# A change to a kernel

A Trainium2 kernel in Tile. Each change is traced through the code before it is run; then its result is given, and at the end why.

## The inputs

From the reference program:

~~~python
D_MODEL = 1024
BATCH = 1
SEQ = 256
DEPTH = 2
N_A_LAYERS = (DEPTH + 1) // 2
N_B_LAYERS = DEPTH - N_A_LAYERS
HEAD_DIM = 64
MEM_HEADS = 4
MEM_WIDTH = MEM_HEADS * HEAD_DIM
PRIMARY_WIDTH = D_MODEL - MEM_WIDTH
B_HEADS = PRIMARY_WIDTH // HEAD_DIM
CONV_CH = PRIMARY_WIDTH
CONV_WIDTH = 31
D_FF = 256 * ((8 * D_MODEL // 3 + 255) // 256)
MOBA_BLOCK = 256
MOBA_TOPK = 3
Q_CHUNK = 16
ROPE_THETA = 500000.0
ROPE_DIM = HEAD_DIM // 4
EPS = 1e-6
kernel_name = 'conformer_conv_moba_yoco_hybrid'
_drawn_inputs = setup_inputs
def setup_inputs(seed: int = 0) -> dict:
    key = jax.random.key(seed)
    it = iter(jax.random.split(key, 64))
    def w(shape, fan_in):
        return jax.random.normal(next(it), shape, jnp.float32) * fan_in ** -0.5
    def gain(shape):
        return 1.0 + 0.01 * jax.random.normal(next(it), shape, jnp.float32)
    def bias(shape):
        return 0.01 * jax.random.normal(next(it), shape, jnp.float32)
    x = jax.random.normal(next(it), (BATCH, SEQ, D_MODEL), jnp.float32)
    mem = jax.random.normal(next(it), (BATCH, 256, D_MODEL), jnp.float32)
    offsets = jax.random.randint(next(it), (BATCH, 1), 0, 8192, dtype=jnp.int32)
    positions = (offsets + jnp.arange(SEQ, dtype=jnp.int32)[None, :]).astype(jnp.int32)
    return {
        'x': x, 'mem': mem, 'positions': positions,
        'ffn1_norm_g': gain((DEPTH, D_MODEL)),
        'ffn1_w_gate': w((DEPTH, D_MODEL, D_FF), D_MODEL),
        'ffn1_w_up': w((DEPTH, D_MODEL, D_FF), D_MODEL),
        'ffn1_w_down': w((DEPTH, D_FF, D_MODEL), D_FF),
        'mix_norm_g': gain((DEPTH, D_MODEL)),
        'mem_norm_g': gain((DEPTH, D_MODEL)),
        'w_mem_kv': w((DEPTH, D_MODEL, 2 * MEM_WIDTH), D_MODEL),
        'mem_q_norm_g': gain((DEPTH, HEAD_DIM)),
        'mem_k_norm_g': gain((DEPTH, HEAD_DIM)),
        'w_o': w((DEPTH, PRIMARY_WIDTH + MEM_WIDTH, D_MODEL), PRIMARY_WIDTH + MEM_WIDTH),
        'ffn2_norm_g': gain((DEPTH, D_MODEL)),
        'ffn2_w_gate': w((DEPTH, D_MODEL, D_FF), D_MODEL),
        'ffn2_w_up': w((DEPTH, D_MODEL, D_FF), D_MODEL),
        'ffn2_w_down': w((DEPTH, D_FF, D_MODEL), D_FF),
        'a_w_in': w((N_A_LAYERS, D_MODEL, 2 * CONV_CH + MEM_WIDTH), D_MODEL),
        'a_dw_kernel': w((N_A_LAYERS, CONV_WIDTH, 1, CONV_CH), CONV_WIDTH),
        'a_dw_bias': bias((N_A_LAYERS, CONV_CH)),
        'a_ln_g': gain((N_A_LAYERS, CONV_CH)),
        'a_ln_b': bias((N_A_LAYERS, CONV_CH)),
        'kv_norm_g': gain((D_MODEL,)),
        'w_kv': w((D_MODEL, 2 * PRIMARY_WIDTH), D_MODEL),
        'k_norm_g': gain((HEAD_DIM,)),
        'b_w_in': w((N_B_LAYERS, D_MODEL, PRIMARY_WIDTH + MEM_WIDTH), D_MODEL),
        'b_q_norm_g': gain((N_B_LAYERS, HEAD_DIM)),
    }
def setup_inputs(seed=0):
    import zlib
    import numpy as np
    out = dict(_drawn_inputs(seed))
    spreads = {}
    factors = {'ffn1_norm_g': 8.0,
     'mix_norm_g': 8.0,
     'mem_norm_g': 8.0,
     'mem_q_norm_g': 8.0,
     'mem_k_norm_g': 8.0,
     'ffn2_norm_g': 8.0,
     'a_dw_bias': 35.936,
     'a_ln_g': 64.0,
     'a_ln_b': 64.0,
     'kv_norm_g': 34.272,
     'k_norm_g': 35.813,
     'b_q_norm_g': 38.359}
    for name, (base, spread) in spreads.items():
        noise = np.random.default_rng([zlib.crc32(name.encode()), seed]).standard_normal(out[name].shape)
        drawn = base * np.exp(spread * noise) if base else spread * noise
        out[name] = __import__('jax').numpy.asarray(drawn.astype(out[name].dtype))
    for name, factor in factors.items():
        out[name] = (out[name] * factor).astype(out[name].dtype)
    return out
~~~

## The kernel

This version passes the check below.

~~~python
from contextlib import ExitStack
import numpy as np
import concourse.bass as bass
import concourse.tile as tile
from concourse import mybir
from concourse._compat import with_exitstack
F32 = mybir.dt.float32
F32R = mybir.dt.float32r
BF16 = mybir.dt.bfloat16
I32 = mybir.dt.int32
AF = mybir.ActivationFunctionType
ALU = mybir.AluOpType
AX = mybir.AxisListType
P = 128
DM = 1024
KD = DM // P
SEQ = 256
NT = SEQ // P
DFF = 2816
KF = DFF // P
HD = 64
MEM_HEADS = 4
MW = MEM_HEADS * HD
PW = DM - MW
BH = PW // HD
NPAIR = BH // 2
CC = PW // P
TAPS = 31
PAD = TAPS - 1
ROT = 16
HALF = ROT // 2
EPS = 1e-6
SCALE = HD ** -0.5
CH = 2048
HC = 1024
NEG = -1e30
SPLIT_CHUNKS = 2
DVE_TAPS = (12, 31, 0, 31, 16, 4)
POOL_TAPS = (19, 0, 31, 0, 15, 0)
PE_TAPS = TAPS - DVE_TAPS[-1] - POOL_TAPS[-1]
MEM_AT = 7
LO_POOL = 4
Q_AT = 6
INV_FREQ = [float.fromhex(h) for h in (
    "0x1.0000000000000p+0", "0x1.8d27600000000p-3", "0x1.3411900000000p-5", "0x1.ddee9e0000000p-8",
    "0x1.72ba420000000p-10", "0x1.1f91f00000000p-12", "0x1.be21880000000p-15", "0x1.5a0f4e0000000p-17")]
TWO_PI = 6.283185307179586
PI_1 = 6.28125
PI_2 = 0.0019340515136718750
PI_3 = TWO_PI - PI_1 - PI_2
ROUND = 12582912.0
V_FFN1, V_MIX, V_MEM, V_FFN2, V_KV = 0, 16, 32, 48, 64
V_TAP = 72
V_CB = V_TAP + CC * TAPS
V_LG = V_CB + CC
V_LB = V_LG + CC
NV = V_LB + CC
TAP_PE = V_TAP + CC * TAPS - PE_TAPS
G_MQ, G_MK, G_K, G_Q = 0, 2, 4, 5
NG = 6
C_ID, C_MASK, C_FREQ = 0, P, 2 * P
NCONST = 2 * P + HALF
@with_exitstack
def tile_kernel(ctx: ExitStack, tc: tile.TileContext, w, xT, memT, pos, vec, hg, const, out):
    nc = tc.nc
    cp = ctx.enter_context(tc.tile_pool(name="cp", bufs=1))
    wp = ctx.enter_context(tc.tile_pool(name="wp", bufs=3))
    yp = ctx.enter_context(tc.tile_pool(name="yp", bufs=2))
    tp = ctx.enter_context(tc.tile_pool(name="tp", bufs=2))
    ps = ctx.enter_context(tc.tile_pool(name="ps", bufs=2, space=bass.MemoryType.PSUM))
    cst = cp.tile([P, NCONST], F32, name="cst")
    vt = cp.tile([P, NV], F32, name="vt")
    gt = cp.tile([P, NG * HD], F32, name="gt")
    pt = cp.tile([P, NT], I32, name="pt")
    x = cp.tile([P, KD, SEQ], F32, name="x")
    mT = cp.tile([P, KD, SEQ], F32, name="mT", tag="t8k")
    ident = cst[:, C_ID:C_ID + P]
    nc.scalar.dma_start(vt[:, :V_TAP], vec[:, :V_TAP])
    raw0 = wp.tile([P, CH], F32, name="raw0", tag="raw", bufs=3)
    nc.sync.dma_start(x[:, :2], xT[:, :2])
    nc.sync.dma_start(raw0[:, :HC // 2], w[0][:, :HC // 2])
    nc.sync.dma_start(x[:, 2:4], xT[:, 2:4])
    nc.sync.dma_start(raw0[:, HC // 2:HC], w[0][:, HC // 2:HC])
    nc.sync.dma_start(x[:, 4:6], xT[:, 4:6])
    nc.sync.dma_start(x[:, 6:], xT[:, 6:])
    nc.sync.dma_start(raw0[:, HC:], w[0][:, HC:])
    nc.scalar.dma_start(cst, const)
    onec = cp.tile([P, 1], F32, name="onec")
    nc.vector.memset(onec, 1.0 / DM)
    onel = cp.tile([P, 1], F32, name="onel")
    nc.vector.memset(onel, 1.0 / PW)
    onem = cp.tile([P, P], F32, name="onem")
    nc.vector.memset(onem, 1.0 / PW)
    mhalf = cp.tile([P, 16], F32, name="mhalf")
    nc.vector.memset(mhalf, -0.5)
    state = {"chunk": 0, "half": 0, "raw": None, "order": False, "last": None}
    def behind(i, other):
        tc.add_manual_dep(i.ins, other.ins.name,
                          mybir.DependencyInfo(mybir.DependencyClass.NoSync, mybir.DependencyReason.DATA),
                          reason="issue order")
    def in_order(i):
        if state["order"] and state["last"] is not None:
            behind(i, state["last"])
        state["last"] = i
    def mmul(*a, **k):
        i = nc.tensor.matmul(*a, **k)
        in_order(i)
        return i
    def transp(*a, **k):
        in_order(nc.tensor.transpose(*a, **k))
    def load_chunk(n):
        if n == 0:
            return raw0
        raw = wp.tile([P, CH], F32, name=f"raw{n}", tag="raw", bufs=3)
        if n < 3:
            nc.sync.dma_start(raw[:, :HC], w[n][:, :HC])
            state["sync"] = nc.sync.dma_start(raw[:, HC:], w[n][:, HC:])
        else:
            state["sync"] = nc.sync.dma_start(raw, w[n])
        return raw
    def raw_chunk():
        assert state["half"] == 0
        state["chunk"] += 1
        return load_chunk(state["chunk"] - 1)
    def half_chunk(lo_after=None):
        n, h = state["chunk"], state["half"]
        if h == 0:
            state["raw"] = load_chunk(n)
        raw = state["raw"][:, h * HC:(h + 1) * HC]
        wh = wp.tile([P, HC], F32R, name=f"wh{n}_{h}", tag="wh", bufs=4)
        wl = wp.tile([P, HC], F32R, name=f"wl{n}_{h}", tag="wl", bufs=4)
        q = HC // 2 if n == 0 and h == 0 else HC
        for c in range(0, HC, q):
            s = slice(c, c + q)
            state["act"] = nc.scalar.activation(wh[:, s], raw[:, s], AF.Copy)
            if lo_after is None:
                state["dve"] = nc.vector.tensor_tensor(wl[:, s], raw[:, s], wh[:, s].bitcast(F32), op=ALU.subtract)
        if lo_after is None:
            pass
        else:
            behind(nc.gpsimd.tensor_tensor(wl, raw, wh.bitcast(F32), op=ALU.subtract), lo_after)
        state["chunk"], state["half"] = (n, 1) if h == 0 else (n + 1, 0)
        return wh, wl
    def tiles_of(n_half, n_lo=0, lo_after=None):
        for n in range(n_half):
            wh, wl = half_chunk(lo_after if n < n_lo else None)
            for i in range(8):
                yield wh[:, i * P:(i + 1) * P], wl[:, i * P:(i + 1) * P]
    def mm3(o, wt, yh, yl, k, first, last):
        h, l = wt
        mmul(o, h, yh[:, k], start=first, stop=False)
        mmul(o, h, yl[:, k], start=False, stop=False)
        mmul(o, l, yh[:, k], start=False, stop=last)
    def mm_group(o, y):
        for k, wt in enumerate(tiles_of(1)):
            mm3(o[:, :SEQ], wt, y[0], y[1], k, k == 0, k == KD - 1)
    def mm3_tok(o, wh, wl, yh, yl, t, k, n, first, last):
        s = slice(t * P, (t + 1) * P)
        c = slice(k % 4 * n, (k % 4 + 1) * n)
        mmul(o, yh[:, k, s], wh[:, c], start=first, stop=False)
        mmul(o, yh[:, k, s], wl[:, c], start=False, stop=False)
        mmul(o, yl[:, k, s], wh[:, c], start=False, stop=last)
    def psum(name, tag="mm", bufs=4):
        return ps.tile([P, 512], F32, name=name, tag=tag, bufs=bufs)
    def y_tiles(name):
        return (yp.tile([P, KD, SEQ], F32R, name=name + "h", tag="yh"),
                yp.tile([P, KD, SEQ], F32R, name=name + "l", tag="yl"))
    def y_both(name):
        return y_tiles(name) + (yp.tile([P, KD, SEQ], F32, name=name + "w", tag="yl"),)
    def scaled_split(y, src, k, g):
        if len(y) == 3:
            yh, yl, yw = y
            nc.scalar.activation(yw[:, k], src, AF.Copy, scale=vt[:, g + k:g + k + 1])
            nc.scalar.activation(yh[:, k], yw[:, k], AF.Copy)
            nc.vector.tensor_tensor(yl[:, k], yw[:, k], yh[:, k].bitcast(F32), op=ALU.subtract)
            return
        yh, yl = y
        nc.scalar.activation(yh[:, k], src, AF.Copy, scale=vt[:, g + k:g + k + 1])
        nc.vector.scalar_tensor_tensor(yl[:, k], src, vt[:, g + k:g + k + 1], yh[:, k].bitcast(F32),
                                       op0=ALU.mult, op1=ALU.subtract)
    def square_sum(name, acc, src, first):
        if first:
            nc.scalar.activation(acc, src, AF.Square)
        else:
            sq = tp.tile([P, SEQ], F32, name=name, tag="sq")
            nc.scalar.activation(sq, src, AF.Square)
            nc.gpsimd.tensor_tensor(acc, acc, sq, op=ALU.add)
    def rstd_cols(name, acc):
        pr = psum(name + "p", "aux", 2)
        for i in range(NT):
            mmul(pr[:, i:i + 1], acc[:, i * P:(i + 1) * P], onec, start=True, stop=True)
        v = tp.tile([P, NT], F32, name=name + "v", tag="rv")
        nc.vector.tensor_scalar(v, pr[:, :NT], EPS, None, op0=ALU.add)
        r = tp.tile([P, NT], F32, name=name, tag="rc", bufs=3)
        nc.gpsimd.tensor_tensor(r, v, mhalf[:, :NT], op=ALU.pow)
        return r
    def bcast_rows(name, r):
        pb = psum(name + "p", "aux", 2)
        for i in range(NT):
            transp(pb[:, i * P:(i + 1) * P], r[:, i:i + 1].to_broadcast([P, P]), ident)
        rb = tp.tile([P, SEQ], F32, name=name, tag="rb")
        nc.vector.tensor_copy(rb, pb[:, :SEQ])
        return rb
    def norm_stats(name, acc):
        r = rstd_cols(name + "r", acc)
        return r, bcast_rows(name + "b", r)
    def new_acc(name):
        return tp.tile([P, SEQ], F32, name=name, tag="acc")
    def ffn(name, y, acc, nexts, store=False, both=False, hook=None):
        yh, yl = y
        hh = cp.tile([P, KF, SEQ], F32R, name=name + "hh", tag="hh")
        hl = cp.tile([P, KF, SEQ], F32R, name=name + "hl", tag="hl")
        rb = None
        for j in range(KF):
            if hook and j > 1:
                with tc.issue_after(state["act"].ins), tc.issue_after(state["dve"].ins), \
                        tc.issue_after(state["sync"].ins):
                    hook(j)
            pg, pu = psum(f"{name}g{j}"), psum(f"{name}u{j}")
            for o in (pg, pu):
                mm_group(o, y)
                if acc is None:
                    acc = new_acc(name + "acc0")
                    with tc.issue_after(state["act"].ins):
                        for k in range(KD):
                            square_sum(f"{name}q0{k}", acc, x[:, k], k == 0)
            if rb is None:
                _, rb = norm_stats(name + "n", acc)
            g = tp.tile([P, SEQ], F32, name=f"{name}gs{j}", tag="g")
            nc.vector.tensor_tensor(g, pg[:, :SEQ], rb, op=ALU.mult)
            s = tp.tile([P, SEQ], F32, name=f"{name}s{j}", tag="s")
            nc.scalar.activation(s, g, AF.Silu)
            h = tp.tile([P, SEQ], F32, name=f"{name}h{j}", tag="h")
            nc.vector.tensor_tensor(h, pu[:, :SEQ], s, op=ALU.mult)
            nc.scalar.activation(hh[:, j], h, AF.Copy)
            nc.vector.tensor_tensor(hl[:, j], h, hh[:, j].bitcast(F32), op=ALU.subtract)
        ys = [(y_both if both else y_tiles)(f"{name}y{i}") for i in range(len(nexts))]
        acc = new_acc(name + "acc")
        it = tiles_of(KD * KF // 8)
        for m in range(KD):
            po = psum(f"{name}o{m}")
            for k in range(KF):
                mm3(po[:, :SEQ], next(it), hh, hl, k, k == 0, k == KF - 1)
            d = tp.tile([P, SEQ], F32, name=f"{name}d{m}", tag="g")
            nc.vector.scalar_tensor_tensor(d, po[:, :SEQ], 0.5, rb, op0=ALU.mult, op1=ALU.mult)
            nc.vector.tensor_tensor(x[:, m], d, x[:, m], op=ALU.add)
            if store:
                nc.sync.dma_start(out[m], x[:, m])
                continue
            for yy, g in zip(ys, nexts):
                scaled_split(yy, x[:, m], m, g)
            square_sum(f"{name}q{m}", acc, x[:, m], m == 0)
        return ys, acc
    def heads_norm(name, t, n):
        sq = tp.tile([P, MW], F32, name=name + "q", tag="sq")
        nc.scalar.activation(sq[:, :n * HD], t, AF.Square)
        ms = tp.tile([P, 4], F32, name=name + "m", tag="ms")
        nc.vector.tensor_reduce(ms[:, :n], sq[:, :n * HD].rearrange("p (h d) -> p h d", d=HD), axis=AX.X, op=ALU.add)
        return ms
    def rope(name, q3, t):
        n = q3.shape[1]
        a = tp.tile([P, 4, ROT], F32, name=name + "a", tag="ra")
        b = tp.tile([P, 4, ROT], F32, name=name + "b", tag="rbb")
        nc.vector.tensor_tensor(a[:, :n], q3[:, :, :ROT], cosT[:, t, None, :].to_broadcast([P, n, ROT]), op=ALU.mult)
        nc.vector.tensor_tensor(b[:, :n, :HALF], q3[:, :, HALF:ROT],
                                sinT[:, t, None, :HALF].to_broadcast([P, n, HALF]), op=ALU.mult)
        nc.vector.tensor_tensor(b[:, :n, HALF:], q3[:, :, :HALF],
                                sinT[:, t, None, HALF:].to_broadcast([P, n, HALF]), op=ALU.mult)
        nc.vector.tensor_tensor(q3[:, :, :ROT], a[:, :n], b[:, :n], op=ALU.add)
    def gain_b(g, n):
        return gt[:, None, g * HD:(g + 1) * HD].to_broadcast([P, n, HD])
    def to_heads_T(name, src, dst, pair0, t):
        pp = psum(name, "aux", 2)
        for i in range(2):
            transp(pp[:, i * P:(i + 1) * P], src[:, i * P:(i + 1) * P], ident)
        nc.scalar.activation(dst[:, pair0:pair0 + 2, t * P:(t + 1) * P],
                             pp[:, :2 * P].rearrange("p (a b) -> p a b", a=2), AF.Copy)
    def proj_tok(name, y, use):
        os_ = [psum(f"{name}{t}") for t in range(NT)]
        if len(y) == 3:
            raw = raw_chunk()
            for k in range(KD):
                for t in range(NT):
                    mmul(os_[t][:, :MW], y[2][:, k, t * P:(t + 1) * P], raw[:, k * MW:(k + 1) * MW],
                                     start=k == 0, stop=k == KD - 1)
            for t in range(NT):
                use(t, os_[t][:, :MW])
            return
        yh, yl = y[:2]
        for k in range(KD):
            if k % 4 == 0:
                wh, wl = half_chunk()
            for t in range(NT):
                mm3_tok(os_[t][:, :MW], wh, wl, yh, yl, t, k, MW, k == 0, k == KD - 1)
        for t in range(NT):
            use(t, os_[t][:, :MW])
    def keys(name, y, r, g, dst, pair0, rot):
        def use(t, o):
            tt = tp.tile([P, MW], F32, name=f"{name}t{t}", tag="tok")
            nc.scalar.activation(tt, o, AF.Copy, scale=r[:, t:t + 1])
            ms = heads_norm(f"{name}s{t}", tt, 4)
            v = tp.tile([P, 4], F32, name=f"{name}v{t}", tag="hv")
            nc.vector.tensor_scalar(v, ms, 1.0 / HD, EPS, op0=ALU.mult, op1=ALU.add)
            rk = tp.tile([P, 4], F32, name=f"{name}r{t}", tag="hr")
            nc.gpsimd.tensor_tensor(rk, v, mhalf[:, :4], op=ALU.pow)
            t3 = tt.rearrange("p (h d) -> p h d", d=HD)
            nc.vector.tensor_tensor(t3, t3, rk[:, :, None].to_broadcast([P, 4, HD]), op=ALU.mult)
            nc.gpsimd.tensor_tensor(t3, t3, gain_b(g, 4), op=ALU.mult)
            if rot:
                rope(f"{name}o{t}", t3, t)
            to_heads_T(f"{name}p{t}", tt, dst, pair0, t)
        proj_tok(name + "k", y, use)
    def values(name, y, r, dst, col0):
        def use(t, o):
            nc.scalar.activation(dst[:, t, col0:col0 + MW], o, AF.Copy, scale=r[:, t:t + 1])
        proj_tok(name + "v", y, use)
    def queries(name, y, r, g, dst, pair0, cdst, head0, rot, defer=None):
        def use(t, o):
            ms = heads_norm(f"{name}s{t}", o, 4)
            qg = tp.tile([P, MW], F32, name=f"{name}t{t}", tag="tok")
            q3 = qg.rearrange("p (h d) -> p h d", d=HD)
            nc.vector.tensor_tensor(q3, o.rearrange("p (h d) -> p h d", d=HD), gain_b(g, 4), op=ALU.mult)
            r2 = tp.tile([P, 1], F32, name=f"{name}r2{t}", tag="r2")
            nc.vector.tensor_scalar(r2, r[:, t:t + 1], r[:, t:t + 1], 1.0 / HD, op0=ALU.mult, op1=ALU.mult)
            v = tp.tile([P, 4], F32, name=f"{name}v{t}", tag="hv")
            nc.vector.tensor_scalar(v, ms, r2, EPS, op0=ALU.mult, op1=ALU.add)
            rq = tp.tile([P, 4], F32, name=f"{name}r{t}", tag="hr")
            nc.gpsimd.tensor_tensor(rq, v, mhalf[:, :4], op=ALU.pow)
            nc.vector.tensor_scalar(cdst[:, head0:head0 + 4, t], rq, r[:, t:t + 1], SCALE, op0=ALU.mult, op1=ALU.mult)
            if rot:
                rope(f"{name}o{t}", q3, t)
            def turn():
                to_heads_T(f"{name}p{t}", qg, dst, pair0, t)
            if defer is None:
                turn()
            else:
                defer.append(turn)
        proj_tok(name + "q", y, use)
    def attend_pair(name, qT, cq, head0, kT, v, vcol0, pair, cat, kc, causal):
        po = {}
        def steps(e):
            hs = slice(e * HD, (e + 1) * HD)
            h = head0 + e
            S = psum(f"{name}s{e}", "sc", 2)
            if causal:
                spans = ((0, P), (P, 3 * P))
                width = 3 * P
            else:
                spans = ((0, SEQ), (SEQ, 2 * SEQ))
                width = 2 * SEQ
            for t, (lo, hi) in enumerate(spans):
                mmul(S[:, lo:hi], qT[hs, pair, t * P:(t + 1) * P], kT[hs, pair, :hi - lo],
                     start=True, stop=not causal)
                if causal:
                    mmul(S[:, hi - P:hi], identb, maskb, start=False, stop=True)
            mx = tp.tile([P, NT], F32, name=f"{name}m{e}", tag="mx")
            if causal:
                for t, (lo, hi) in enumerate(spans):
                    nc.vector.tensor_reduce(mx[:, t:t + 1], S[:, lo:hi], axis=AX.X, op=ALU.max)
            else:
                nc.vector.tensor_reduce(mx, S.rearrange("p (t k) -> p t k", t=NT), axis=AX.X, op=ALU.max)
            nb = tp.tile([P, NT], F32, name=f"{name}n{e}", tag="nb")
            nc.vector.scalar_tensor_tensor(nb, mx, -1.0, cq[:, h, :], op0=ALU.mult, op1=ALU.mult)
            pr = tp.tile([P, 512], F32, name=f"{name}p{e}", tag="pr")
            sm = tp.tile([P, NT], F32, name=f"{name}u{e}", tag="sm")
            for t, (lo, hi) in enumerate(spans):
                nc.scalar.activation(pr[:, lo:hi], S[:, lo:hi], AF.Exp, bias=nb[:, t:t + 1],
                                     scale=cq[:, h, t:t + 1], accum_out=sm[:, t:t + 1])
            rs = tp.tile([P, NT], F32, name=f"{name}rs{e}", tag="rs")
            nc.vector.reciprocal(rs, sm)
            for t, (lo, hi) in enumerate(spans):
                nc.vector.tensor_scalar(pr[:, lo:hi], pr[:, lo:hi], rs[:, t:t + 1], None, op0=ALU.mult)
            yield
            pp = psum(f"{name}pp{e}", "aux", 2)
            if causal:
                blocks = ((0, 0), (P, P), (2 * P, 2 * P))
            else:
                blocks = ((0, 0), (P, 2 * P), (2 * P, P), (3 * P, 3 * P))
            for src, dst in blocks:
                transp(pp[:, dst:dst + P], pr[:, src:src + P], ident)
            pT = tp.tile([P, 512], F32, name=f"{name}t{e}", tag="pT")
            nc.scalar.activation(pT[:, :width], pp[:, :width], AF.Copy)
            yield
            if e == 0:
                po[0] = psum(name + "o")
            o = po[0]
            vc = slice(vcol0 + e * HD, vcol0 + (e + 1) * HD)
            mmul(o[hs, :SEQ], v[:, 0, vc], pT[:, :SEQ], start=True, stop=False)
            if causal:
                mmul(o[hs, P:SEQ], v[:, 1, vc], pT[:, SEQ:SEQ + P], start=False, stop=True)
            else:
                mmul(o[hs, :SEQ], v[:, 1, vc], pT[:, SEQ:], start=False, stop=True)
            if e == 1:
                ch, cl = cat
                nc.scalar.activation(ch[:, kc], o[:, :SEQ], AF.Copy)
                nc.vector.tensor_tensor(cl[:, kc], o[:, :SEQ], ch[:, kc].bitcast(F32), op=ALU.subtract)
            yield
        return steps(0), steps(1)
    def run(pair):
        for st in pair:
            for _ in st:
                pass
    def mem_prep(layer):
        y = y_tiles(f"my{layer}")
        for k in range(KD):
            scaled_split(y, mT[:, k], k, V_MEM + layer * KD)
        return y
    def mem_kv(layer, y, rm):
        kT = cp.tile([P, 2, SEQ], F32, name=f"mk{layer}", tag="mk")
        v = cp.tile([P, NT, MW], F32, name=f"mv{layer}", tag="mv")
        keys(f"mk{layer}", y, rm, G_MK + layer, kT, 0, False)
        values(f"mv{layer}", y, rm, v, 0)
        return kT, v
    def out_proj(name, cat, g, *lo):
        pos = [psum(f"{name}o{i}") for i in range(KD // 2)]
        o = [pos[m // 2][:, m % 2 * SEQ:(m % 2 + 1) * SEQ] for m in range(KD)]
        it = tiles_of(KD, *lo)
        first = {}
        def mm(m, k, last):
            (h, l), (yh, yl) = next(it), cat
            i = mmul(o[m], h, yh[:, k], start=m % 2 == 0 and k == CC, stop=False, skip_group_check=True)
            if k == CC:
                first[m] = i
                if m % 2:
                    behind(i, first[m - 1])
            mmul(o[m], h, yl[:, k], start=False, stop=False, skip_group_check=True)
            mmul(o[m], l, yh[:, k], start=False, stop=last, skip_group_check=True)
        for m in range(KD):
            for k in range(CC, KD):
                mm(m, k, False)
        yield
        ys = y_tiles(name + "y")
        acc = new_acc(name + "acc")
        for m in range(KD):
            for k in range(CC):
                mm(m, k, k == CC - 1)
            nc.vector.tensor_tensor(x[:, m], o[m], x[:, m], op=ALU.add)
            scaled_split(ys, x[:, m], m, g)
            square_sum(f"{name}q{m}", acc, x[:, m], m == 0)
        yield ys, acc
    y = y_tiles("y0")
    for k in range(KD):
        scaled_split(y, x[:, k], k, V_FFN1)
    kv0 = []
    def prepare(j):
        if j == MEM_AT:
            my = mem_prep(0)
            kv0.extend(mem_kv(0, my, rm))
        if j >= 10:
            for i in range((j - 10) * 4, min((j - 9) * 4, PE_TAPS)):
                nc.scalar.activation(diag[:, i], ident, AF.Copy, scale=vt[:, TAP_PE + i:TAP_PE + i + 1])
        if j != 3:
            return
        nc.sync.dma_start(vt[:, V_TAP:], vec[:, V_TAP:])
        nc.sync.dma_start(pt, pos)
        nc.sync.dma_start(gt, hg)
        nc.sync.dma_start(mT, memT)
        nc.vector.tensor_copy(identb, ident)
        nc.vector.tensor_copy(maskb, cst[:, C_MASK:C_MASK + P])
        posf = cp.tile([P, NT], F32, name="posf")
        nc.vector.tensor_copy(posf, pt)
        ang = cp.tile([P, NT, HALF], F32, name="ang")
        for i in range(NT):
            nc.vector.tensor_scalar(ang[:, i], cst[:, C_FREQ:C_FREQ + HALF], posf[:, i:i + 1], None, op0=ALU.mult)
        for shift, dst in ((0.25, cosT), (0.0, sinT)):
            kk = tp.tile([P, NT, HALF], F32, name="kk", tag="kk")
            nc.vector.tensor_scalar(kk, ang, 1.0 / TWO_PI, shift, op0=ALU.mult, op1=ALU.add)
            nc.vector.tensor_scalar(kk, kk, ROUND, ROUND, op0=ALU.add, op1=ALU.subtract)
            rr = tp.tile([P, NT, HALF], F32, name="rr", tag="rr")
            nc.vector.scalar_tensor_tensor(rr, kk, -PI_1, ang, op0=ALU.mult, op1=ALU.add)
            nc.vector.scalar_tensor_tensor(rr, kk, -PI_2, rr, op0=ALU.mult, op1=ALU.add)
            nc.vector.scalar_tensor_tensor(rr, kk, -PI_3, rr, op0=ALU.mult, op1=ALU.add)
            if shift:
                nc.vector.tensor_scalar(rr, rr, TWO_PI / 4, None, op0=ALU.add)
            nc.vector.tensor_scalar(rr, rr, 3.1415925, -3.1415925, op0=ALU.min, op1=ALU.max)
            nc.scalar.activation(dst[:, :, HALF:], rr, AF.Sin)
            if shift:
                nc.vector.tensor_copy(dst[:, :, :HALF], dst[:, :, HALF:])
            else:
                nc.vector.tensor_scalar(dst[:, :, :HALF], dst[:, :, HALF:], -1.0, None, op0=ALU.mult)
        macc = tp.tile([P, SEQ], F32, name="macc", tag="macc", bufs=1)
        for k in range(KD):
            square_sum(f"mq{k}", macc, mT[:, k], k == 0)
        nc.vector.tensor_copy(rm, rstd_cols("rm_", macc))
    identb = cp.tile([P, P], BF16, name="identb")
    maskb = cp.tile([P, P], BF16, name="maskb")
    cosT = cp.tile([P, NT, ROT], F32, name="cosT")
    sinT = cp.tile([P, NT, ROT], F32, name="sinT")
    rm = cp.tile([P, NT], F32, name="rm")
    diag = cp.tile([P, PE_TAPS, P], F32, name="diag", tag="kv")
    (y,), acc = ffn("a", y, None, (V_MIX,), both=True, hook=prepare)
    hp = cp.tile([P, CC, PAD + SEQ], F32, name="hp", tag="hh")
    cv = cp.tile([P, CC, SEQ], F32, name="cv", tag="hl")
    nc.gpsimd.memset(hp[:, :, :PAD], 0.0)
    acc_p = [psum("cvp0", "aux", 2), psum("cvp1", "sc", 2)]
    last = psum("cvp2")
    tap = [[vt[:, V_TAP + c * TAPS + i:V_TAP + c * TAPS + i + 1] for i in range(TAPS)] for c in range(CC)]
    bias = [vt[:, V_CB + c:V_CB + c + 1] for c in range(CC)]
    rr = {}
    def whole_group(o, raw, i, ks):
        for k in ks:
            mmul(o[:, :SEQ], raw[:, (i * KD + k) * P:(i * KD + k + 1) * P], y[2][:, k], start=k == 0, stop=k == KD - 1)
    def glu_in(c):
        pa, pg = psum(f"ca{c}"), psum(f"cg{c}")
        if c == 0:
            mm_group(pa, y)
            state["order"] = True
            r = rstd_cols("cnr", acc)
            it = enumerate(tiles_of(1))
            for k, wt in it:
                mm3(pg[:, :SEQ], wt, y[0], y[1], k, k == 0, k == KD - 1)
                if k == 4:
                    rr["b"] = bcast_rows("cnb", r)
            rr["r"] = r
        elif c < SPLIT_CHUNKS:
            mm_group(pa, y)
            mm_group(pg, y)
        else:
            raw = raw_chunk()
            whole_group(pa, raw, 0, range(KD))
            whole_group(pg, raw, 1, range(KD))
        with tc.high_priority():
            g = tp.tile([P, SEQ], F32, name=f"cgs{c}", tag="g")
            nc.vector.tensor_tensor(g, pg[:, :SEQ], rr["b"], op=ALU.mult)
            s = tp.tile([P, SEQ], F32, name=f"cs{c}", tag="s")
            nc.scalar.activation(s, g, AF.Sigmoid)
            a = tp.tile([P, SEQ], F32, name=f"cas{c}", tag="h")
            nc.vector.tensor_tensor(a, pa[:, :SEQ], rr["b"], op=ALU.mult)
            nc.vector.tensor_tensor(hp[:, c, PAD:], a, s, op=ALU.mult)
    def win(c, i):
        return hp[:, c, i:i + SEQ]
    def conv(c):
        nd, np_ = DVE_TAPS[c], POOL_TAPS[c]
        bi = bias[c]
        if np_:
            nc.scalar.activation(cv[:, c], win(c, nd), AF.Identity, scale=tap[c][nd], bias=bias[c])
            for i in range(nd + 1, nd + np_):
                q = tp.tile([P, SEQ], F32, name=f"cq{c}_{i}", tag="cvq")
                nc.scalar.activation(q, win(c, i), AF.Copy, scale=tap[c][i])
                state["pool"] = nc.gpsimd.tensor_tensor(cv[:, c], cv[:, c], q, op=ALU.add)
            bi = None
        if nd:
            o = last[:, :SEQ] if c == CC - 1 else acc_p[c == 1][:, (c == 3) * SEQ:((c == 3) + 1) * SEQ]
            for i in range(nd):
                end = i == nd - 1 and bi is not None and c < CC - 1
                if i == 0 and c < CC - 1:
                    nc.vector.tensor_scalar(o, win(c, 0), tap[c][0], bi, op0=ALU.mult,
                                            op1=ALU.bypass if bi is None else ALU.add)
                else:
                    nc.vector.scalar_tensor_tensor(cv[:, c] if end else o, win(c, i), tap[c][i], o,
                                                   op0=ALU.mult, op1=ALU.add)
            if c == CC - 1:
                nc.scalar.activation(cv[:, c], o, AF.Identity, bias=bias[c])
            elif bi is None:
                nc.vector.tensor_tensor(cv[:, c], o, cv[:, c], op=ALU.add)
    qT = cp.tile([P, 2, SEQ], F32, name="q0T", tag="q0T")
    cq = cp.tile([P, MEM_HEADS, NT], F32, name="cq0", tag="cq")
    kT, v = kv0
    for c in range(CC):
        glu_in(c)
        if c < CC - 1:
            conv(c)
    taps5 = iter(range(PE_TAPS))
    def last_conv(n):
        for _, i in zip(range(n), taps5):
            mmul(last[:, :SEQ], diag[:, i], win(CC - 1, DVE_TAPS[-1] + i), start=i == 0, stop=i == PE_TAPS - 1)
    turns = []
    queries("mq0", y, rr["r"], G_MQ, qT, 0, cq, 0, False, turns)
    cat = y_tiles("cat0")
    heads = [st for pr_ in range(2)
             for st in attend_pair(f"am0{pr_}", qT, cq, 2 * pr_, kT, v, pr_ * P, pr_, cat, CC + pr_, False)]
    last_conv(12)
    for turn in turns:
        turn()
    last_conv(TAPS)
    with tc.high_priority():
        conv(CC - 1)
    next(heads[0])
    next(heads[1])
    pm = psum("lnm", "aux", 2)
    for c in range(CC):
        mmul(pm[:, :SEQ], onem, cv[:, c], start=c == 0, stop=c == CC - 1)
    with tc.high_priority():
        mean = tp.tile([P, SEQ], F32, name="mean", tag="mean", bufs=1)
        nc.vector.tensor_copy(mean, pm[:, :SEQ])
        sqs = []
        for c in range(CC):
            nc.vector.tensor_tensor(cv[:, c], cv[:, c], mean, op=ALU.subtract)
            sq = tp.tile([P, SEQ], F32, name=f"lq{c}", tag="lq", bufs=3)
            nc.scalar.activation(sq, cv[:, c], AF.Square)
            sqs.append(sq)
    next(heads[0])
    next(heads[2])
    next(heads[0])
    next(heads[1])
    next(heads[3])
    next(heads[1])
    with tc.high_priority():
        pv = psum("lnv", "aux", 2)
        for c in range(CC):
            for i in range(NT):
                mmul(pv[:, i:i + 1], sqs[c][:, i * P:(i + 1) * P], onel, start=c == 0 and i == 0,
                     stop=c == CC - 1, skip_group_check=True)
        vc = tp.tile([P, NT], F32, name="lnvc", tag="rv")
        nc.vector.tensor_scalar(vc, pv[:, :NT], EPS, None, op0=ALU.add)
        rl = tp.tile([P, NT], F32, name="lnr", tag="rc", bufs=3)
        nc.gpsimd.tensor_tensor(rl, vc, mhalf[:, :NT], op=ALU.pow)
    next(heads[2])
    next(heads[2])
    rlb = bcast_rows("lnb", rl)
    for c in range(CC):
        z = tp.tile([P, SEQ], F32, name=f"lz{c}", tag="g")
        nc.vector.tensor_tensor(z, cv[:, c], rlb, op=ALU.mult)
        p_ = tp.tile([P, SEQ], F32, name=f"lp{c}", tag="s")
        nc.scalar.activation(p_, z, AF.Silu, scale=vt[:, V_LG + c:V_LG + c + 1], bias=vt[:, V_LB + c:V_LB + c + 1])
        nc.scalar.activation(cat[0][:, c], p_, AF.Copy)
        nc.vector.tensor_tensor(cat[1][:, c], p_, cat[0][:, c].bitcast(F32), op=ALU.subtract)
    next(heads[3])
    next(heads[3])
    oproj = out_proj("oa", cat, V_FFN2, LO_POOL, state["pool"])
    next(oproj)
    state["order"] = False
    y, acc = next(oproj)
    (ykv, y), acc = ffn("b", y, acc, (V_KV, V_FFN1 + KD))
    rkv = rstd_cols("rkv", acc)
    kvs = cp.tile([P, 2 * NPAIR * SEQ], F32, name="kvs", tag="kv")
    kTs = kvs[:, :NPAIR * SEQ].rearrange("p (a s) -> p a s", a=NPAIR)
    vs = kvs[:, NPAIR * SEQ:].rearrange("p (t c) -> p t c", t=NT)
    for i in range(3):
        keys(f"sk{i}", ykv, rkv, G_K, kTs, 2 * i, True)
    for i in range(3):
        values(f"sv{i}", ykv, rkv, vs, i * MW)
    kv1 = []
    def prepare1(j):
        if j == MEM_AT:
            my = mem_prep(1)
            kv1.extend(mem_kv(1, my, rm))
    (y,), acc = ffn("c", y, acc, (V_MIX + KD,), hook=prepare1)
    r = rstd_cols("rq", acc)
    qT = cp.tile([P, KD, SEQ], F32, name="q1T", tag="t8k")
    cq = cp.tile([P, BH + MEM_HEADS, NT], F32, name="cq1", tag="cq1")
    queries("mq1", y, r, G_MQ + 1, qT, NPAIR, cq, BH, False)
    for i in range(3):
        queries(f"bq{i}", y, r, G_Q, qT, 2 * i, cq, 4 * i, True)
    kT, v = kv1
    cat = y_tiles("cat1")
    mq = qT[:, NPAIR:]
    for pr_ in range(2):
        run(attend_pair(f"am1{pr_}", mq, cq, BH + 2 * pr_, kT, v, pr_ * P, pr_, cat, CC + pr_, False))
    for pr_ in range(NPAIR):
        run(attend_pair(f"ab{pr_}", qT, cq, 2 * pr_, kTs, vs, pr_ * P, pr_, cat, pr_, True))
    oproj = out_proj("ob", cat, V_FFN2 + KD)
    next(oproj)
    y, acc = next(oproj)
    ffn("d", y, acc, (), store=True)
    assert state["chunk"] * CH * P == w.shape[0] * CH * P, state
def _pack_weights(np_, d):
    parts = []
    def a_tiles(m, ks, ncol):
        return m.reshape(ks, P, ncol, P).transpose(1, 2, 0, 3)
    def chunks(t):
        t = t.reshape(P, -1, CH)
        parts.append(t.transpose(1, 0, 2))
    def pair(m0, m1, n):
        a, b = a_tiles(m0, KD, n), a_tiles(m1, KD, n)
        chunks(np_.stack([a, b], axis=2))
    def cols(m):
        n = m.shape[1] // MW
        chunks(m.reshape(KD, P, n, MW).transpose(1, 2, 0, 3))
    def out_w(m):
        t = a_tiles(m, KD, KD)
        chunks(t[:, :, CC:])
        chunks(t[:, :, :CC])
    def ffn_kv(which, layer, memory):
        pair(d[f"{which}_w_gate"][layer], d[f"{which}_w_up"][layer], KF)
        if memory:
            up = parts.pop()
            cols(d["w_mem_kv"][layer])
            kv = parts.pop()
            parts.append(np_.concatenate([up[:MEM_AT], kv, up[MEM_AT:]], axis=0))
        chunks(a_tiles(d[f"{which}_w_down"][layer], KF, KD))
    ffn_kv("ffn1", 0, True)
    w_in = d["a_w_in"][0]
    pair(w_in[:, :PW], w_in[:, PW:2 * PW], CC)
    up = parts.pop()
    cols(w_in[:, 2 * PW:])
    q = parts.pop()
    parts.append(np_.concatenate([up[:Q_AT], q, up[Q_AT:]], axis=0))
    out_w(d["w_o"][0])
    ffn_kv("ffn2", 0, False)
    cols(d["w_kv"])
    ffn_kv("ffn1", 1, True)
    b_in = d["b_w_in"][0]
    cols(np_.concatenate([b_in[:, PW:], b_in[:, :PW]], axis=1))
    out_w(d["w_o"][1])
    ffn_kv("ffn2", 1, False)
    return np_.ascontiguousarray(np_.concatenate(parts, axis=0))
def _pack_vectors(np_, d):
    def c(v):
        return v.reshape(-1, P).T
    parts = []
    for n in ("ffn1_norm_g", "mix_norm_g", "mem_norm_g", "ffn2_norm_g"):
        parts += [c(d[n][0]), c(d[n][1])]
    parts.append(c(d["kv_norm_g"]))
    taps = d["a_dw_kernel"][0, :, 0, :]
    parts.append(taps.reshape(TAPS, CC, P).transpose(2, 1, 0).reshape(P, CC * TAPS))
    parts += [c(d["a_dw_bias"][0]), c(d["a_ln_g"][0]), c(d["a_ln_b"][0])]
    return np_.ascontiguousarray(np_.concatenate(parts, axis=1))
def _constants(np_):
    c = np_.zeros((P, NCONST), np_.float32)
    c[:, C_ID:C_ID + P] = np_.eye(P, dtype=np_.float32)
    q, k = np_.arange(P)[:, None], np_.arange(P)[None, :]
    c[:, C_MASK:C_MASK + P] = np_.where(k <= q, 0.0, NEG)
    c[:, C_FREQ:] = np_.asarray(INV_FREQ, np_.float32)[None, :]
    return c
def kernel(**inputs):
    import concourse.bacc as bacc
    from concourse.bass_utils import run_bass_kernel_spmd
    d = {k: np.asarray(v) for k, v in inputs.items()}
    def tr(a):
        return np.ascontiguousarray(a[0].T.reshape(KD, P, SEQ).transpose(1, 0, 2))
    hg = np.concatenate([d["mem_q_norm_g"][0], d["mem_q_norm_g"][1], d["mem_k_norm_g"][0], d["mem_k_norm_g"][1],
                         d["k_norm_g"], d["b_q_norm_g"][0]])
    arrays = {
        "w": _pack_weights(np, d),
        "xT": tr(d["x"]),
        "memT": tr(d["mem"]),
        "pos": np.ascontiguousarray(d["positions"].reshape(NT, P).T),
        "vec": _pack_vectors(np, d),
        "hg": np.ascontiguousarray(np.broadcast_to(hg[None, :], (P, NG * HD))),
        "const": _constants(np),
    }
    nc = bacc.Bacc("TRN2", target_bir_lowering=False, num_devices=1)
    args = [nc.dram_tensor(f"in_{n}", a.shape, mybir.dt.from_np(a.dtype), kind="ExternalInput").ap()
            for n, a in arrays.items()]
    out = nc.dram_tensor("out", (KD, P, SEQ), F32, kind="ExternalOutput").ap()
    with tile.TileContext(nc, schedule_with_timeline_sim=True) as tc:
        tile_kernel(tc, *args, out)
    r = run_bass_kernel_spmd(nc, [{f"in_{n}": a for n, a in arrays.items()}], core_ids=[0])
    got = r.results[0]["out"]
    return np.ascontiguousarray(got.reshape(DM, SEQ).T)[None]
~~~

## The check

Each version is built for the chip and then run in the instruction-level simulator with its race detector on. The run must end, and the outputs must be finite and agree with the reference within bounds. A version can fail by a data race, a semaphore race, a deadlock, NaN or inf, wrong values, a read of memory that it has not written, or a refusal by the build. The simulator fills memory that was never written with NaN and refuses most reads of bytes that still belong to an earlier tile. Tile gives a tile its slot at its first write; tiles of one tag take their slots in the order in which the code first writes them, while other ready work may be reordered; a deadlock over slots is found when the kernel is built.

## Change 1, to the kernel above

~~~diff
--- before.py
+++ after.py
@@ -38,7 +38,7 @@
 DVE_TAPS = (12, 31, 0, 31, 16, 4)
 POOL_TAPS = (19, 0, 31, 0, 15, 0)
 PE_TAPS = TAPS - DVE_TAPS[-1] - POOL_TAPS[-1]
-MEM_AT = 7
+MEM_AT = 9
 LO_POOL = 4
 Q_AT = 6
 INV_FREQ = [float.fromhex(h) for h in (
@@ -75,6 +75,10 @@
     x = cp.tile([P, KD, SEQ], F32, name="x")
     mT = cp.tile([P, KD, SEQ], F32, name="mT", tag="t8k")
     ident = cst[:, C_ID:C_ID + P]
+    onec = cp.tile([P, 1], F32, name="onec")
+    nc.vector.memset(onec, 1.0 / DM)
+    warm = cp.tile([P, 1], F32, name="warm")
+    nc.scalar.activation(warm, onec, AF.Silu)
     nc.scalar.dma_start(vt[:, :V_TAP], vec[:, :V_TAP])
     raw0 = wp.tile([P, CH], F32, name="raw0", tag="raw", bufs=3)
     nc.sync.dma_start(x[:, :2], xT[:, :2])
@@ -84,9 +88,6 @@
     nc.sync.dma_start(x[:, 4:6], xT[:, 4:6])
     nc.sync.dma_start(x[:, 6:], xT[:, 6:])
     nc.sync.dma_start(raw0[:, HC:], w[0][:, HC:])
-    nc.scalar.dma_start(cst, const)
-    onec = cp.tile([P, 1], F32, name="onec")
-    nc.vector.memset(onec, 1.0 / DM)
     onel = cp.tile([P, 1], F32, name="onel")
     nc.vector.memset(onel, 1.0 / PW)
     onem = cp.tile([P, P], F32, name="onem")
@@ -167,7 +168,7 @@
                 yp.tile([P, KD, SEQ], F32R, name=name + "l", tag="yl"))
     def y_both(name):
         return y_tiles(name) + (yp.tile([P, KD, SEQ], F32, name=name + "w", tag="yl"),)
-    def scaled_split(y, src, k, g):
+    def scaled_split(y, src, k, g, on_dve=False):
         if len(y) == 3:
             yh, yl, yw = y
             nc.scalar.activation(yw[:, k], src, AF.Copy, scale=vt[:, g + k:g + k + 1])
@@ -175,7 +176,10 @@
             nc.vector.tensor_tensor(yl[:, k], yw[:, k], yh[:, k].bitcast(F32), op=ALU.subtract)
             return
         yh, yl = y
-        nc.scalar.activation(yh[:, k], src, AF.Copy, scale=vt[:, g + k:g + k + 1])
+        if on_dve:
+            nc.vector.tensor_scalar(yh[:, k], src, vt[:, g + k:g + k + 1], None, op0=ALU.mult)
+        else:
+            nc.scalar.activation(yh[:, k], src, AF.Copy, scale=vt[:, g + k:g + k + 1])
         nc.vector.scalar_tensor_tensor(yl[:, k], src, vt[:, g + k:g + k + 1], yh[:, k].bitcast(F32),
                                        op0=ALU.mult, op1=ALU.subtract)
     def square_sum(name, acc, src, first):
@@ -222,6 +226,7 @@
                 if acc is None:
                     acc = new_acc(name + "acc0")
                     with tc.issue_after(state["act"].ins):
+                        nc.scalar.dma_start(cst, const)
                         for k in range(KD):
                             square_sum(f"{name}q0{k}", acc, x[:, k], k == 0)
             if rb is None:
@@ -440,7 +445,7 @@
         yield ys, acc
     y = y_tiles("y0")
     for k in range(KD):
-        scaled_split(y, x[:, k], k, V_FFN1)
+        scaled_split(y, x[:, k], k, V_FFN1, k % 2 == 1)
     kv0 = []
     def prepare(j):
         if j == MEM_AT:
@@ -449,7 +454,7 @@
         if j >= 10:
             for i in range((j - 10) * 4, min((j - 9) * 4, PE_TAPS)):
                 nc.scalar.activation(diag[:, i], ident, AF.Copy, scale=vt[:, TAP_PE + i:TAP_PE + i + 1])
-        if j != 3:
+        if j != 5:
             return
         nc.sync.dma_start(vt[:, V_TAP:], vec[:, V_TAP:])
         nc.sync.dma_start(pt, pos)
~~~

### Trace

1. The diff, hunk by hunk.
 - `MEM_AT` 7 to 9: moves `mem_prep(0)`/`mem_kv` in `prepare` and `prepare1`, and the insertion point of the kv chunk in `_pack_weights`.
 - `onec` and its memset move up; new `warm` [P,1] tile in `cp`, written by a Silu activation.
 - The load of `cst` leaves the start.
 - `scaled_split` gains `on_dve`: VectorE writes `yh[:, k]` (F32R).
 - `nc.scalar.dma_start(cst, const)` now sits in `ffn`, under `if acc is None`, inside `issue_after(state["act"].ins)`.
 - The first split loop uses VectorE for odd k.
 - The setup in `prepare` runs at j == 5 instead of 3.

2. Chunk order with `MEM_AT = 9`. In `ffn`, each j consumes `mm_group` for pg and for pu: two half chunks, so one chunk per j. `hook(j)` runs before the groups of j. At j = 9, chunks 0..8 are consumed and `state["half"]` is 0. `mem_kv` calls keys then values, each `proj_tok` with a two-tile y: `half_chunk` at k = 0 and k = 4, one chunk each, so chunks 9 and 10. The packer does `up[:MEM_AT], kv, up[MEM_AT:]`: `cols(w_mem_kv)` has n = 512/256 = 2 chunks, placed at 9 and 10. The gate/up pair gives 22·1024/2048 = 11 chunks, so 9 is in range. The same holds in `prepare1`, packed with memory=True. The orders agree. The final assertion is unaffected, as the total is unchanged.

3. Does `prepare` at j = 5 still precede its users? `rm` is written by `tensor_copy(rm, rstd_cols(...))` at j = 5; the first reader is `keys` at j = 9. `mT` is loaded at j = 5 and read at j = 5 by `square_sum` and at j = 9 by `mem_prep`. `gt` is loaded at 5 and read in keys at 9. `vt[:, V_TAP:]` is loaded at 5 and read by the diag loop at j = 10. `identb`, `maskb`, `cosT`, `sinT` are used much later. All reads follow the writes.

4. Diag: j >= 10 means only j = 10, as KF = 22 gives j up to 21; the loop covers (j-10)*4 to (j-9)*4, capped at PE_TAPS = 31-4-0 = 27. j = 10: 0..3; j = 16: 24..26; j = 17 onward: empty range. This needs KF = 22, which corrects the chunk figure as well: pair(gate, up, KF) is 22 column tiles × 2 × 8 × 128 = 45056 columns, /2048 = 22 chunks. That agrees with one chunk per j, and 9 remains in range.

5. `cst` readers. Between the start and the new DMA in `ffn`, what touches `cst`? `ident` is only a view; the first split reads `vt` and `x`. In `ffn("a")`, j = 0, hook is not called for j <= 1. `mm_group(pg)` reads y and weights; then `acc is None` traces the cst DMA and the square sums. `norm_stats` follows after the pu group: `bcast_rows` transposes with `ident`, traced after the DMA, so a RAW dependency exists. The next reads are at j = 5 (`cst[:, C_MASK...]`, frequencies). Nobody reads earlier. The call is made once, since ffn "b", "c", "d" receive a non-None acc, and `acc` is set inside the first `o` iteration.

6. `cst` and `const` in scope: `ffn` is a nested function in `tile_kernel`, whose parameters include `const`, and `cst` is a local. Neither name is assigned in `ffn`, so closures resolve. The DMA issued from ScalarE is HWDGE, and has no cast.

7. Does `issue_after` tolerate a DMA on ScalarE? `state["act"]` at that moment is the last activation of `half_chunk` in the first group. The block adds a NoSync edge from each instruction traced on that engine. The DMA is on the Activation queue, like the square activations. `hook` already traces `nc.sync.dma_start` under `issue_after(state["sync"].ins)`. Can a cycle form? The edge goes from an earlier activation to a later DMA; the earlier activation depends on raw0 and the wh slots only, not on cst. No cycle.

8. `warm`: the activation reads `onec`, after its VectorE memset; Tile inserts the wait. Silu on a finite 1/1024 gives a finite value. Its tile is 4 bytes wide, padded to little, in its own tag "warm". Nobody reads it. Is a written but unread tile a fault? Its release depends on its one accessor, the activation; nothing requires a reader. The name is unique. Does the Silu function need a table? Silu is already used by the kernel, and the compiler places loads before any activation that needs one, per the Trainium skill's ScalarE page. So a miss cannot occur.

9. SBUF growth: one [P,1] tile. Could the total sit near the limit? A sum in bytes per partition for `cp`: cst 264·4 = 1056; vt: V_TAP 72 + 6·31 + 18 = 276, 1104; gt 1536; x 8192; t8k 8192; hh and hl 22·256·4 = 22528 each; mhalf 64; onem 512; identb, maskb 256 each; cosT, sinT 128 each; kv: max(27·512 = 13824, 2·6·256·4 = 12288) = 13824; mk 2048; mv 2048; q0T 2048; cq's 32 and 128; small ones under 400. Sum about 87000. `wp`: raw 3·8192 = 24576, wh and wl 4·4096 each = 32768: 57344. `yp`: yh, yl 2·8192 each = 32768. `tp`: 1 KiB tiles sq, acc, rb, g, s, h, tok, cvq ×2 = 16384; pr, pT 2·2048 each = 8192; macc, mean 1024 each; lq 3072; small ones about 1500. That is near 31200. The total is near 208300 against about 208 KiB = 212992: a margin near 4.6 KiB, so bytes matter. The growth is 4 bytes, or 32 with padding, against about 4600.

10. Added up finer: cp = 1056+1104+1536+8+8192+8192+4+4+512+64+256+256+128+128+8+8+64+13824+22528·2+2048·3+32+(10... BH = 12, +4 = 16 heads ·2·4 =)128+4 (warm) = 86708. tp = 16384+8192+2048+3072, then rv 16, rc 24, ms 32, ra and rbb 512+512, hv, hr 64, r2 8, mx, nb, sm, rs 64, kk, rr 256 = 31184. Total 86708+57344+32768+31184 = 208004. Under 32-byte padding the small tiles add some hundreds of bytes at most. It stays under 212992.

11. `on_dve`: `nc.vector.tensor_scalar(yh[:, k], src, vt[...], None, op0=ALU.mult)`. Output F32R, input F32, pointer scalar [P,1] F32. Is a VectorE write of an F32R tile legal, and does it round? `wl` is F32R written by VectorE already, so the output dtype is accepted as a producer. `yl` is then src·g − yh, read back through bitcast. Whatever rounding yh received, yl carries the remainder, so yh + yl stays src·g. All operands start at partition 0, hence no quadrant mix. The same-engine read-after-write of yh by the next VectorE instruction needs a semaphore, and Tile tracks that.

12. Would VectorE leave yh unrounded, giving yl = 0 and a lossy matmul? `wl` rests on the F32R output conversion for low halves only, where loss is slight. The output dtype is float32r, and the engine computes fp32 internally and converts on write; rounding by dtype on ScalarE and not VectorE is supported by no line. Even then, yh feeds one ffn input for half of k, with an error of float32r size, partial only.

13. Slots and deadlock. The hook at j = 5 traces `macc`, and `rstd_cols` uses "aux" PSUM with 2 buffers and "rc" with 3: norm r at j = 0, then `rm_` at 5, copied to `rm`. At j = 9, keys and values take two "mm" PSUM tiles each, before pg9/pu9 are first written; the four mm slots rotate as they did. `y` tag yh: y0, my0, then ay: my0 takes the second slot, and ay waits for y0's or my0's release. `my0` ends at j = 9, before ay at 22. `t8k`: mT lives until `mem_prep(1)` in ffn c, before q1T. `kv` diag is first written at j = 10. The y_both `w` tile in tag yl: aw then al need both yl slots, y0l and my0l, both finished.

14. Edges in the hook: `issue_after(state["act"])`, `state["dve"]` and `state["sync"]` all refer to earlier chunk work, chunk 8 at j = 9. Instructions of `keys` wait behind it; chunk 8 does not wait on them. Inside, the raw load of chunk 9 needs raw6's slot, released by earlier splits. No cycle.

15. Weighing. The riskiest new access is the transposes' read of `ident` through the late `cst` load; `nc.scalar.dma_start(cst, const)`, traced before `norm_stats`, closes it. The VectorE write of F32R is the remaining numeric doubt, offset by the bitcast remainder in `yl`. Forecast: the version passes.

Verdict before the run: it passes the check (chance of passing: 88 in 100).

### Result

The version passed the check.

## Why change 1 passed

A near version read memory that it had not written, or went out of bounds:

~~~text
RuntimeError: Attempt to read data for sbuf tensor cst_70 (id: 6) accessed memory that's uninitialized
~~~

From that version to this one:

~~~diff
--- before.py
+++ after.py
@@ -117,6 +117,4 @@
             nc.sync.dma_start(raw[:, :HC], w[n][:, :HC])
             state["sync"] = nc.sync.dma_start(raw[:, HC:], w[n][:, HC:])
-            if n == 1:
-                nc.sync.dma_start(cst, const)
         else:
             state["sync"] = nc.sync.dma_start(raw, w[n])
@@ -229,4 +227,5 @@
                     acc = new_acc(name + "acc0")
                     with tc.issue_after(state["act"].ins):
+                        nc.scalar.dma_start(cst, const)
                         for k in range(KD):
                             square_sum(f"{name}q0{k}", acc, x[:, k], k == 0)
~~~

At j = 0, after both groups, `if rb is None` calls `norm_stats`; its `bcast_rows` transposes with `ident`, a view of `cst`. This is the first read of `cst`. The change removes the early load and puts `nc.scalar.dma_start(cst, const)` under `if acc is None`, after the first `mm_group`, so the write is written before that read. Tile tracks dependencies through tile access history, so the transposes wait for the DMA. `issue_after(state["act"].ins)` only adds a NoSync issue edge.

The near version put the load in `load_chunk` under `if n == 1`. Chunk 0 feeds both groups of j = 0, one half each, and `load_chunk(1)` is first called in the pg group of j = 1. There the transposes precede any write of `cst` in the code, so no dependency can make them wait. Its message names `cst_70` as uninitialized; it does not name the reader, which is likely the j = 0 transpose.

The move of `MEM_AT` holds because one constant drives both the hook and `_pack_weights`: the two memory chunks are 9 and 10 in both.

On a chip. No chip run of this version is shown, and a pass in the simulator leaves that open.

The trace in hindsight. The forecast was right. Step 5 decided it, by the order of the `cst` load and the `ident` read. Step 2 is false in "The gate/up pair gives 22·1024/2048 = 11 chunks": 22 × 2 × 8 × 128 = 45056 columns, or 22 chunks, as step 4 says. Step 4 is false in "j >= 10 means only j = 10": its condition holds for j = 10 to 21, and taps are written for j = 10 to 16, as its own next words give. Step 12 rests on a guess about how VectorE writes F32R, and step 10 on a guess about padding; its sum of 208004 bytes recounts. The pass settles in the simulator that the build finds space and accepts the VectorE F32R output, and that values stay within bounds. It does not show how that output rounds.

To carry over. When a constant's load is moved later in a Tile kernel, find the first instruction in code order that reads it, through views such as `ident` too, and check that the load is traced before it; a load tied to a chunk number must be placed by the trip that first requests that chunk.
